# A change to a kernel

A Trainium2 kernel in raw Bass. Each change is traced through the code before it is run; then its result is given, and at the end why.

## The inputs

From the reference program:

~~~python
D_MODEL = 1024
BATCH = 1
SEQ = 512
DEPTH = 2
CHUNK = 64
N_A_LAYERS = DEPTH // 2
N_B_LAYERS = DEPTH - N_A_LAYERS
A_HEADS = 8
A_DQK = D_MODEL // 16
A_DV = D_MODEL // 8
A_QK = A_HEADS * A_DQK
A_V = A_HEADS * A_DV
A_IN = 2 * A_QK + 2 * A_V + 2 * A_HEADS
B_HEADS = 16
B_DH = D_MODEL // B_HEADS
B_DIM = B_HEADS * B_DH
LEFT_CHUNKS = 8
BAND = (LEFT_CHUNKS + 1) * CHUNK
MAX_REL = 256
N_REL = 2 * MAX_REL + 1
D_FF = -(-8 * D_MODEL // (3 * 256)) * 256
EPS = 1e-6
NEG_INIT = -1e30
DEPTH_2 = 1
HEAD_DIM = 64
DA_HEADS = 4
DA_QK = DA_HEADS * 2 * HEAD_DIM
DA_V = DA_HEADS * 2 * HEAD_DIM
NA_HEADS = 8
NA_W = NA_HEADS * HEAD_DIM
GRID_W = 64
NA_ROWS = 8
NA_COLS = 16
Q_BLOCK = 128
D_FF_2 = int(math.ceil(8 * D_MODEL / 3 / 256) * 256)
IN_COLS = 2 * DA_QK + DA_V + 3 * NA_W + 2 * D_MODEL
NEG = -1e30
_drawn_inputs = setup_inputs
def setup_inputs(seed=0):
    out = dict(first_inputs(seed))
    for name, value in second_inputs(seed + 1).items():
        if name != "x":
            out[name + "_2"] = value
    return out
def setup_inputs(seed=0):
    import zlib
    import numpy as np
    out = dict(_drawn_inputs(seed))
    spreads = {}
    factors = {'b_rel_bias': 3.807,
     'kv_norm_g': 3.245,
     'lambda_q1_2': 8.0,
     'subln_w_2': 3.631,
     'rpb_2': 4.007,
     'post_mix_w_2': 3.373,
     'pre_ffn_w_2': 3.435,
     'post_ffn_w_2': 4.84}
    for name, (base, spread) in spreads.items():
        noise = np.random.default_rng([zlib.crc32(name.encode()), seed]).standard_normal(out[name].shape)
        drawn = base * np.exp(spread * noise) if base else spread * noise
        out[name] = __import__('jax').numpy.asarray(drawn.astype(out[name].dtype))
    for name, factor in factors.items():
        out[name] = (out[name] * factor).astype(out[name].dtype)
    return out
~~~

## The kernel

This version passes the check below. Parts that the changes do not touch are left out, as marked.

~~~python
import math
from contextlib import ExitStack
import concourse.bass as bass
from concourse import mybir
F32 = mybir.dt.float32
F32R = mybir.dt.float32r
ACT = mybir.ActivationFunctionType
ALU = mybir.AluOpType
P = 128
S = 512
D = 1024
DT = D // P
TT = S // P
EPS = 1e-6
CHUNK = 64
A_HEADS, A_DQK, A_DV = 8, 64, 128
B_HEADS, DH = 16, 64
MAX_REL = 256
N_REL = 2 * MAX_REL + 1
DFF = 2816
HALVES = (12, 10)
DA_HEADS = 4
NA_HEADS, NA_ROWS, NA_COLS, GRID_W = 8, 8, 16, 64
NEG = -1e30
LN_EXP = "natural_log_exp_and_others"
LAMBDA_INIT = 0.8 - 0.6 * math.exp(0.0)
SCALE = DH ** -0.5
UP = 1.0 / SCALE
SLOT = 8 * 256
(MIX0, FFN0, KVN, MIX1, FFN1, FINAL, PREMIX, POSTMIX, PREFFN, POSTFFN) = (8 * i for i in range(10))
GHEAD, BGATE2, SUBLN, NGAIN = 80, 88, 104, 105
FINPRE = NGAIN
EXT = 640
RPW = 127
NRO = 14
class Stage:
    def __init__(self, name, kind, blocks, kt=DT):
        self.name, self.kind, self.blocks, self.kt = name, kind, blocks, kt
def plan():
    st = {}
    def add(name, kind, blocks, kt=DT, squares=False):
        st[name] = Stage(name, kind, blocks, kt)
        st[name].squares = squares
# ... lines 44 to 73 left out
        x.b0, x.h0, x.r0, x.s0 = b, h, r, s
# ... lines 75 to 82 left out
def weights_of(stage):
    return stage.kt * (P if stage.kind == "down" else 256)
class Stream:
    def __init__(self, st, names, rate):
        self.blocks = [(st[n], i) for n in names for i in range(st[n].blocks)]
        self.first = self.blocks[0][0].b0
        units = [(stage, i, u) for stage, i in self.blocks for u in range(stage.units)]
        assert sum(rate) == len(units), (sum(rate), len(units))
        self.steps, self.ended, n = [], [], 0
        for r in rate:
            mine = units[n:n + r]
            n += r
            self.steps.append(mine)
            self.ended.append([stage.b0 + i for stage, i, u in mine if u == stage.units - 1])
    def part(self, step, i, of):
        if step >= len(self.steps):
            return []
        mine = self.steps[step]
        return mine[len(mine) * i // of:len(mine) * (i + 1) // of]
    def step_of(self, b):
        return next((s for s, e in enumerate(self.ended) if b in e), -1)
    def splits(self, step):
        last = self.first + len(self.blocks)
        return [b + 2 for b in ([self.first - 1] if step == -1 else self.ended[step] if step < len(self.ended) else [])
                if b + 2 <= last]
A_PAIRS, A_PHASES = A_HEADS // 2, 5
A_RATE = [6, 9, 7, 7, 15, 7, 9, 7, 7, 16, 7, 9, 7, 7, 13, 6, 9, 7, 7, 14, 6, 5, 5]
B_STEPS = 4 * B_HEADS // 2
B_RATE = [8] * 6 + [6] * 16 + [5] * 10 + [7] * 2
C_STEPS, DA_STEPS = 4 * (DA_HEADS + NA_HEADS // 2), 4 * DA_HEADS
C_RATE = [6] * 24 + [7] * 8 + [4] * 2
C_SCORE0, C_TURN0, C_INV0, C_HEAD0 = 2 * B_STEPS, 2 * B_STEPS, B_STEPS, B_HEADS // 2
def c_turns(step):
    return C_TURN0 + step + max(0, step - DA_STEPS)
def c_inverses(step):
    return C_INV0 + 3 * min(step, DA_STEPS) + max(0, step - DA_STEPS)
def build(nc, x, a_w_in, a_b_gate, a_g_head, a_w_out, b_w_q, b_rel_bias, b_w_o, kv_norm_g, w_kv,
# ... lines 120 to 122 left out
    st = plan()
# ... lines 124 to 127 left out
    with ExitStack() as ctx:
        def sem(name):
            return ctx.enter_context(nc.semaphore(name))
        def sb(name, shape, dt=F32):
            return ctx.enter_context(nc.sbuf_tensor(name, shape, dt))
# ... lines 133 to 150 left out
        KB = 1024
        region_base = nc.sbuf_base
        sb("region", [P, 104 * KB // 4])
        def at(name, kb, shape, dt=F32):
            return nc.alloc_sbuf_tensor_at(name, shape, dt, offset=region_base + int(kb * KB))
# ... lines 156 to 171 left out
        qk = at("qk", 0, [P, DT, S])
# ... lines 173 to 200 left out
        bq = at("bq", 32, [P, 4, S])
        relb = at("relb", 40, [P, 2, 2, S])
        yh = at("yh", 0, [P, DT, S], F32R)
        yl = at("yl", 16, [P, DT, S], F32R)
        cva = at("cva", 16, [P, TT, 512])
        qkb = at("qkb", 24, [P, DT, S])
        cvb = at("cvb", 40, [P, TT, 512])
        absd = at("absd", 56, [P, 896])
        rpt = at("rpt", 72, [P, 2, 2, NRO, GRID_W])
        yah = at("yah", 88, [P, 4, S], F32R)
        yal = at("yal", 96, [P, 4, S], F32R)
        yaw = at("yaw", 96, [P, 4, S])
        ybh = at("ybh", 24, [P, 4, S], F32R)
        ybl = at("ybl", 32, [P, 4, S], F32R)
        za = at("za", 0, [P, DT, S])
        mgh = at("mgh", 48, [P, DT, S], F32R)
        mgl = at("mgl", 0, [P, DT, S], F32R)
        mixed = at("mixed", 88, [P, DT, S])
        psum = ctx.enter_context(nc.psum_tensor("psum", [P, 8, S], F32))
        ext_dram = nc.dram_tensor("ext_scratch", [B_HEADS, EXT], F32, kind="Internal").ap()
        rp_dram = nc.dram_tensor("rp_scratch", [NA_HEADS * 15, RPW], F32, kind="Internal").ap()
        w_loaded = [sem("w_loaded0"), sem("w_loaded1")]
        w_hi, w_lo = sem("w_hi"), sem("w_lo")
        mm_done = sem("mm_done")
        block_out = sem("block_out")
# ... lines 226 to 244 left out
        lam_step, lam_exp, lam_mm = sem("lam_step"), sem("lam_exp"), sem("lam_mm")
        o_step, o_ready = sem("o_step"), sem("o_ready")
        a_gn, a_floor, a_gm, a_s, a_d, a_mask, a_p = (
            sem(n) for n in ("a_gn", "a_floor", "a_gm", "a_s", "a_d", "a_mask", "a_p"))
        a_den, a_abs, a_max, a_lnd, a_r, a_hs, a_sq, a_ss, a_ln, a_t, a_f, a_y, a_hi, a_lo = (
            sem(n) for n in ("a_den", "a_abs", "a_max", "a_lnd", "a_r", "a_hs", "a_sq", "a_ss", "a_ln", "a_t", "a_f",
                             "a_y", "a_hi", "a_lo"))
        s_done, s_biased, s_exp, s_inv, s_prob = (sem(n) for n in ("s_done", "s_biased", "s_exp", "s_inv", "s_prob"))
        t_done, t_out, pv_done, y_hi, y_lo = (sem(n) for n in ("t_done", "t_out", "pv_done", "y_hi", "y_lo"))
        d_sq, d_ss, d_ln, d_rs, d_full, absd_ready, absd_scaled = (
            sem(n) for n in ("d_sq", "d_ss", "d_ln", "d_rs", "d_full", "absd_ready", "absd_scaled"))
        post_scaled, rt_done, rt_out, post_ready, tok_rs, ot_done, ot_out, stored = (
            sem(n) for n in ("post_scaled", "rt_done", "rt_out", "post_ready", "tok_rs", "ot_done", "ot_out", "stored"))
        EVENT = {"x": 0, "A_outB": 1, "down01": 2, "B_outB": 3, "down11": 4, "C_out": 5, "post_mix": 6, "down21": 7}
        SPLIT = {"x": (0, xh, xl, MIX0), "A_outB": (1, x2h, x2l, FFN0), "down01": (2, xh, xl, KVN),
                 "B_outB": (3, x2h, x2l, FFN1), "down11": (4, xh, xl, FINPRE), "post_mix": (5, xh, xl, PREFFN)}
        a_stream = Stream(st, a_names, A_RATE)
        b_stream = Stream(st, ["B_v0", "B_k1", "B_q1", "B_v1", "B_k2", "B_q2", "B_v2", "B_k3", "B_q3", "B_v3",
                               "B_outA"], B_RATE)
        c_stream = Stream(st, c_names, C_RATE)
        block = ctx.enter_context(nc.Block())
        def run_pairs(eng, stage_, step, start):
            n = stage_.blocks // 2 - 1
            if n - start > 1:
                with eng.Fori(start, n) as j:
                    step(j, 0)
                    step(j, 1)
            else:
                for j in range(start, n):
                    step(j, 0)
                    step(j, 1)
        @block.sync
        def _(sp):
            def sources(name, i):
                s = st[name]
                def cols(w, c, n):
                    return w[:, bass.ds(c, n)].rearrange("(k p) n -> p k n", p=P)
# ... lines 282 to 315 left out
                        dst = stage[:, par, r * P:(r + k) * P].rearrange("p (k n) -> p k n", k=k)
                        sp.dma_start(dst, w[:, bass.ds(c, P)].rearrange("(k p) n -> p k n", p=P)
                                     ).then_inc(w_loaded[par], 16)
                    return
                src, (k, n) = sources(name, b - s.b0)
                dst = stage[:, par, 0:2 * k * n].rearrange("p (a k n) -> p a k n", a=2, k=k)
                for a in range(2):
                    sp.dma_start(dst[:, a], src[a]).then_inc(w_loaded[par], 16)
            def load_neighbour_bias(p):
                if p < 2:
                    sp.wait_ge(mm_done, st["down11"].b0)
                else:
                    sp.wait_ge(s_biased, C_SCORE0 + 2 * (DA_STEPS + 4 * (p - 1)))
                for a in range(2):
                    for half in range(2):
                        src = bass.AP(rp_dram.tensor, (15 * (2 * p + a) + 1 - half) * RPW,
                                      [[1, GRID_W], [RPW, NRO], [1, GRID_W]])
                        sp.dma_start(rpt[64 * half:64 * half + 64, p % 2, a], src).then_inc(rpt_in[p % 2], 16)
            def load_pair_bias(p):
                if p < 2:
                    sp.wait_ge(mm_done, st["down01"].b0 + 8)
                else:
                    sp.wait_ge(s_biased, 8 * (p - 1))
                src = bass.AP(ext_dram.tensor, 2 * p * EXT, [[1, P], [EXT, 2], [1, S]])
                sp.dma_start(relb[:, p % 2], src).then_inc(relb_in[p % 2], 16)
            def load_one(s, name, i):
                load(s, name, (i // 2) if s.blocks > 1 else 0, (s.b0 + i) % 2)
            def load_b_stream():
                p = 2
                for m, (s, i) in enumerate(b_stream.blocks):
                    if s.name == "B_k1":
                        load_pair_bias(0)
                        load_pair_bias(1)
                    while p < B_HEADS // 2 and b_stream.step_of(s.b0 + i - 4) + 1 >= 4 * p - 4:
                        load_pair_bias(p)
                        p += 1
                    load_one(s, s.name, i)
            def load_c_stream():
                load_neighbour_bias(0)
                load_neighbour_bias(1)
                p = 2
                for s, i in c_stream.blocks:
                    while p < NA_HEADS // 2 and c_stream.step_of(s.b0 + i - 4) + 2 >= DA_STEPS + 4 * (p - 1):
                        load_neighbour_bias(p)
                        p += 1
                    load_one(s, s.name, i)
            def load_stage(name):
                s = st[name]
                if s.blocks == 1:
                    load_one(s, name, 0)
                    return
                with nc.sync.Fori(0, s.blocks // 2) as j:
                    load(s, name, j, 0)
                    load(s, name, j, 1)
# ... lines 370 to 406 left out
        def _(pool):
# ... lines 408 to 448 left out
            nc.gpsimd.iota(absd[:, :], pattern=[[2, 896]], base=-768, channel_multiplier=-2,
                           allow_small_or_imprecise_dtypes=True).then_inc(absd_ready, 1)
            pool.wait_ge(const, 13)
            for p in range(NA_HEADS // 2):
# ... lines 453 to 457 left out
        def _(act):
            def split(pair, b, par, n, merges=0):
                act.wait_ge(w_loaded[par], (pair + 1) * 32 + merges * 16)
                if not isinstance(b, int) or b >= 2:
                    act.wait_ge(mm_done, b - 1)
                nc.scalar.copy(wh[:, par, 0:n], stage[:, par, 0:n]).then_inc(w_hi, 1)
            def part_hi(which, t, src):
                n, hi, lo, gain = SPLIT[which]
                nc.scalar.activation(hi[:, bass.ds(t, 1), :], src, ACT.Identity,
                                     scale=gains[:, bass.ds(t + gain, 1)]).then_inc(n_hi, 1)
# ... lines 468 to 489 left out
            def epilogue(name, b, i, par):
                s = st[name]
                if s.kind == "up":
                    t = s.h0 + i
                    act.wait_ge(h_in, t + 1)
                    nc.scalar.activation(work[:, 1, :], work[:, 0, :], ACT.Sigmoid).then_inc(h_sig, 1)
                    act.wait_ge(h_full, t + 1)
                    nc.scalar.copy(hidh[:, bass.ds(i, 1), :], work[:, 2 + par:3 + par, :]).then_inc(h_hi, 1)
                elif s.squares:
                    outputs(name, b, i, par)
            def merge_epilogue(j, par):
                act.wait_ge(m_in, j + 1)
                nc.scalar.activation(work[:, 2 * par, :], work[:, 2 * par, :], ACT.Sigmoid,
                                     bias=gains[:, bass.ds(j + BGATE2 + DT, 1)]).then_inc(m_sig, 1)
                nc.scalar.activation(za[:, bass.ds(j, 1), :], za[:, bass.ds(j, 1), :], ACT.Sigmoid,
                                     bias=gains[:, bass.ds(j + BGATE2, 1)]).then_inc(m_sig, 1)
                act.wait_ge(m_sum, j + 1)
                nc.scalar.copy(mgh[:, bass.ds(j, 1), :], work[:, 2 * par + 1:2 * par + 2, :]).then_inc(m_hi, 1)
            def merges_before(s, j):
                if s.kind == "merge":
                    return j + 1
                return st["C_merge"].blocks // 2 if s.b0 > st["C_merge"].b0 else 0
            def linear(name, norm=None):
                s = st[name]
                def step(j, par):
                    b = s.b0 + 2 * j + par
                    split(s.b0 // 2 + j + par, b + 1, 1 - par, weights_of(s), merges_before(s, j + par))
                    if norm and isinstance(j, int) and j == par == 0:
                        norm()
                    finish(j, par)
                def finish(j, par):
                    if s.kind == "merge":
                        merge_epilogue(2 * j + par, par)
                    else:
                        epilogue(name, s.b0 + 2 * j + par, 2 * j + par, par)
# ... lines 525 to 533 left out
            def split_of(b):
                s = blocks[b]
                split(b // 2, b, b % 2, weights_of(s), merges_before(s, (b - s.b0) // 2))
            def gate_logarithm(b):
                c = int(blocks[b].name[3])
                z = og[:, 2 * c:2 * c + 2, :]
                act.wait_ge(block_out, b + 1)
                act.wait_ge(g_step, 11)
                act.wait_ge(o_ready, c)
                nc.scalar.activation(otmp[:, :, :], z, ACT.Abs).then_inc(o_step, 1)
                act.wait_ge(o_step, 3 * c + 1)
                nc.scalar.activation(otmp[:, :, :], otmp[:, :, :], ACT.Exp, scale=-1.0).then_inc(o_step, 1)
                act.wait_ge(o_step, 3 * c + 2)
                nc.scalar.activation(otmp[:, :, :], otmp[:, :, :], ACT.Ln, bias=1.0).then_inc(o_step, 1)
            def attention_a():
# ... lines 549 to 571 left out
                for s in range(len(A_RATE)):
# ... lines 573 to 587 left out
                    if j == 1 and p >= 1:
                        for a in range(2):
                            e = 2 * p - 2 + a
                            act.wait_ge(a_y, e + 1)
                            nc.scalar.copy(ygh[:, e, :], hs[:, a, :]).then_inc(a_hi, 1)
                    if j == 1 and p < A_PAIRS:
                        if p >= 1:
# ... lines 595 to 621 left out
            def attention_b():
# ... lines 623 to 630 left out
                for s in range(B_STEPS + 2):
# ... lines 632 to 649 left out
                    if s % TT == 1 and s > TT:
                        p = s // TT - 1
                        act.wait_ge(pv_done, p + 1)
                        nc.scalar.copy(yh[:, p, :], psum[:, 7, :]).then_inc(y_hi, 1)
                    for b in b_stream.splits(s):
                        split_of(b)
                linear("B_outB")
            def root(k):
                act.wait_ge(norm_sum, k + 1)
                nc.scalar.activation(rs[:, :], psum[:, 4, :], ACT.Sqrt, bias=eps[:, 0:1]).then_inc(norm_root, 1)
            def feed_forward(f):
                def norm():
                    root((1, 3, 6)[f])
                    nc.scalar.preload_act_table(ACT.Sigmoid)
                linear(f"up{f}0", norm)
                linear(f"down{f}0")
                if f == 2:
                    for i in range(2 * TT):
                        t, a = divmod(i, 2)
                        act.wait_ge(rt_done, i + 1)
                        nc.scalar.copy(result[:, t, 512 * a:512 * a + 512], psum[:, 4 + i % 2, :]).then_inc(rt_out, 1)
                linear(f"up{f}1")
                nc.scalar.preload_act_table(ACT.Sqrt)
                linear(f"down{f}1")
            def rows_of_rs(n):
                act.wait_ge(rst_t, n + 1)
                nc.scalar.copy(rst[:, :, :], psum[:, 6, 0:TT * 8].rearrange("p (t h) -> p t h", t=TT)).then_inc(rst_ready, 1)
            def attention_c():
                first = st["C_qa0"].b0
                split_of(first + 1)
                root(4)
                act.wait_ge(fin_step, 2)
                nc.scalar.activation(work[:, 0, :], work[:, 0, :], ACT.Sqrt, bias=eps[:, 0:1]).then_inc(fin_root, 1)
                split_of(first + 2)
                split_of(first + 3)
                rows_of_rs(2)
                nc.scalar.preload_act_table_set(LN_EXP)
                for b in c_stream.splits(-1):
                    split_of(b)
                for s in range(C_STEPS + 2):
                    if s < C_STEPS:
                        for a in range(2):
                            g = C_SCORE0 + 2 * s + a
                            row = work[:, g % 4, :]
                            act.wait_ge(s_biased, g + 1)
                            nc.scalar.activation(row, row, ACT.Exp, bias=rowmax[:, g:g + 1], scale=-1.0,
                                                 accum_out=rowsum[:, g:g + 1]).then_inc(s_exp, 1)
                    n, part = divmod(s, TT)
                    head = n - 1
                    if 0 <= head < DA_HEADS and part == 2:
                        act.wait_ge(d_ss, head + 1)
                        nc.scalar.activation(ss[:, :], psum[:, 6, :], ACT.Ln, bias=eps[:, 1:2]).then_inc(d_ln, 1)
                        act.wait_ge(d_ln, head + 1)
                        nc.scalar.activation(ss[:, :], ss[:, :], ACT.Exp, scale=-0.5).then_inc(d_rs, 1)
                    if 0 <= head < DA_HEADS and part == 3:
                        act.wait_ge(d_full, head + 1)
                        nc.scalar.copy(yah[:, head, :], yaw[:, head, :]).then_inc(y_hi, 1)
                    u = s - 1
                    if 0 <= u < C_STEPS:
                        qt = u % TT
                        if qt == 0 and u:
                            act.wait_ge(pv_done, C_HEAD0 + u // TT)
                        for a in range(1 if u < DA_STEPS else 2):
                            act.wait_ge(t_done, c_turns(u) + a + 1)
                            nc.scalar.copy(pt[:, a, :, qt * P:(qt + 1) * P],
                                           psum[:, 6, :].rearrange("p (k q) -> p k q", q=P)).then_inc(t_out, 1)
                    if part == 1 and head >= 0:
                        act.wait_ge(pv_done, C_HEAD0 + head + 1)
                        if head < DA_HEADS:
                            nc.scalar.activation(ss[:, :], psum[:, 7, :], ACT.Square).then_inc(d_sq, 1)
                        else:
                            nc.scalar.copy(ybh[:, head - DA_HEADS, :], psum[:, 7, :]).then_inc(y_hi, 1)
                    for b in c_stream.splits(s):
                        split_of(b)
                nc.scalar.preload_act_table(ACT.Sigmoid)
                linear("C_merge")
            for t in range(2):
                act.wait_ge(xt_done, t + 1)
                nc.scalar.copy(res[:, t, :], psum[:, 4 + t, :]).then_inc(xt_out, 1)
            act.wait_ge(gain_t, 1)
            nc.scalar.copy(gains[:, 0:NGAIN], psum[:, 7, 0:NGAIN]).then_inc(gain_out, 1)
            act.wait_ge(gate_in, 16)
            nc.scalar.copy(wgh[:, :, :], wg[:, :, :]).then_inc(wg_hi, 1)
            act.wait_ge(lam_step, 2)
            nc.scalar.activation(lam[0:1, 2:4], lam[0:1, 0:2], ACT.Exp).then_inc(lam_exp, 1)
            for t in range(DT):
                if t >= 2:
                    act.wait_ge(xt_done, t + 1)
                    nc.scalar.copy(res[:, t, :], psum[:, 4 + t % 2, :]).then_inc(xt_out, 1)
                act.wait_ge(xt_out, t + 1)
                if t == 0:
# ... lines 741 to 766 left out
        def _(dve):
            vec = nc.vector
            def split(b, par, n):
                dve.wait_ge(w_hi, b + 1)
                vec.tensor_tensor(wl[:, par, 0:n], stage[:, par, 0:n], wh[:, par, 0:n].bitcast(F32),
                                  ALU.subtract).then_inc(w_lo, 1)
            def add_square(event, t, buf):
                dve.wait_ge(tile_sq, t + 8 * event + 1)
                dve.wait_ge(ss_zero, event + 1)
                if not isinstance(t, int) or 8 * event + t:
                    dve.wait_ge(ss_added, t + 8 * event)
                vec.tensor_tensor(ss[:, :], ss[:, :], work[:, buf, :], ALU.add).then_inc(ss_added, 1)
            def part_lo(which, t, src):
                n, hi, lo, gain = SPLIT[which]
                dve.wait_ge(n_hi, t + DT * n + 1)
                vec.scalar_tensor_tensor(out=lo[:, bass.ds(t, 1), :], in0=src, scalar=gains[:, bass.ds(t + gain, 1)],
                                         in1=hi[:, bass.ds(t, 1), :].bitcast(F32),
                                         op0=ALU.mult, op1=ALU.subtract).then_inc(n_lo, 1)
            def outputs(name, i, par, two):
                for a in range(2 if two else 1):
# ... lines 787 to 789 left out
                    if name == "down01":
                        dve.wait_ge(q_hi, t + 1)
                        vec.scalar_tensor_tensor(out=x2l[:, bass.ds(t, 1), :], in0=res[:, bass.ds(t, 1), :],
                                                 scalar=gains[:, bass.ds(t + MIX1, 1)],
                                                 in1=x2h[:, bass.ds(t, 1), :].bitcast(F32),
                                                 op0=ALU.mult, op1=ALU.subtract).then_inc(q_lo, 1)
                    add_square(EVENT[name], t, 2 * par + a if two else par)
                    if name == "down11":
# ... lines 798 to 800 left out
            def epilogue(name, b, i, par):
# ... lines 802 to 805 left out
                if name[:3] in ("A_q", "A_k"):
                    t = 2 * int(name[3]) + 4 * "qk".index(name[2])
                    vec.tensor_tensor(qk[:, t:t + 2], ps, both, ALU.mult).then_inc(block_out, 1)
                elif name[:3] in ("C_q", "C_k"):
                    t = 2 * int(name[4]) + 4 * "qk".index(name[2])
                    dst = (qk if name[3] == "a" else qkb)[:, t:t + 2]
                    vec.tensor_tensor(dst, ps, both, ALU.mult).then_inc(block_out, 1)
                elif name[:3] == "C_v":
                    dve.wait_ge(rst_ready, 3)
                    c = int(name[4])
                    dst = (cva if name[3] == "a" else cvb)[:, :, c * 256:c * 256 + 256]
                    vec.tensor_tensor(dst, ps.rearrange("p a (t n) -> p (a t) n", n=256),
                                      rst[:, :, 0:1].to_broadcast([P, TT, 256]), ALU.mult).then_inc(block_out, 1)
                elif name[:3] in ("A_v", "B_v"):
                    dve.wait_ge(rst_ready, 1 + "AB".index(name[0]))
# ... lines 821 to 882 left out
                def step(j, par):
                    split(s.b0 + 2 * j + par + 1, 1 - par, weights_of(s))
                    if norm and isinstance(j, int) and j == par == 0:
                        norm()
                    finish(j, par)
                def finish(j, par):
                    b = s.b0 + 2 * j + par
                    if s.kind == "merge":
                        merge_epilogue(b, 2 * j + par, par)
                    else:
                        epilogue(name, b, 2 * j + par, par)
# ... lines 894 to 902 left out
            def split_of(b):
                split(b, b % 2, weights_of(blocks[b]))
            def epilogue_of(b):
                s = blocks[b]
                epilogue(s.name, b, b - s.b0, b % 2)
            def gate_finish(b):
                c = int(blocks[b].name[3])
                z = og[:, 2 * c:2 * c + 2, :]
                dve.wait_ge(o_step, 3 * c + 3)
                vec.scalar_tensor_tensor(out=z, in0=z, scalar=0.0, in1=otmp[:, :, :],
                                         op0=ALU.min, op1=ALU.subtract).then_inc(o_ready, 1)
            def attention_a():
# ... lines 915 to 949 left out
                for s in range(len(A_RATE) + 1):
                    p, j = divmod(s, A_PHASES)
                    def blocks_of_phase():
                        if s >= 1:
                            for b in a_stream.ended[s - 1]:
                                epilogue_of(b)
                        for b in a_stream.splits(s - 1):
                            split_of(b)
                        if s >= 2:
                            for b in a_stream.ended[s - 2]:
                                if blocks[b].kind == "gate":
                                    gate_finish(b)
                    def probabilities(t):
                        for a in range(2):
                            g, n = 8 * p + 2 * t + a, S - t * P
                            c = 2 * P if t == 3 else 0
                            dve.wait_ge(a_s, 8 * p + 8 if t >= 2 else g + 1)
                            dve.wait_ge(a_mask, g + 1)
                            row = pt[:, a, t, 0:n]
                            vec.scalar_tensor_tensor(out=row, in0=psum[:, 4 + a, c:c + n], scalar=SCALE, in1=row,
                                                     op0=ALU.mult, op1=ALU.mult).then_inc(a_p, 1)
# ... lines 971 to 977 left out
                    if j == 1 and p >= 1:
                        for a in range(2):
                            e = 2 * p - 2 + a
                            dve.wait_ge(a_hi, e + 1)
                            vec.tensor_tensor(ygl[:, e, :], hs[:, a, :], ygh[:, e, :].bitcast(F32),
                                              ALU.subtract).then_inc(a_lo, 1)
                    if p < A_PAIRS and j in (2, 3):
                        for t in ((), (), (1,), (2, 3))[j]:
# ... lines 986 to 1004 left out
            def attention_b():
# ... lines 1006 to 1011 left out
                for s in range(B_STEPS + 3):
                    p, qt = divmod(s, TT)
                    n = (qt + 1) * P
                    if s < B_STEPS:
                        if qt == 0:
                            dve.wait_ge(relb_ready, p + 1)
                        for a in range(2):
                            g = 2 * s + a
                            dve.wait_ge(s_done, g + 1)
                            if g >= 4:
                                dve.wait_ge(t_done, g - 3)
# ... lines 1023 to 1025 left out
                    if qt == 2 and p >= 1:
                        dve.wait_ge(y_hi, p)
                        vec.tensor_tensor(yl[:, p - 1, :], psum[:, 7, :], yh[:, p - 1, :].bitcast(F32),
                                          ALU.subtract).then_inc(y_lo, 1)
                    if 1 <= s <= len(b_stream.ended):
                        for b in b_stream.ended[s - 1]:
# ... lines 1032 to 1043 left out
            def norm_scale(k):
                dve.wait_ge(norm_root, k + 1)
                vec.reciprocal(rs[:, :], rs[:, :]).then_inc(norm_rs, 1)
                if k != 4:
                    vec.memset(ss[:, :], 0.0).then_inc(ss_zero, 1)
                dve.wait_ge(norm_rs, k + 1)
            def feed_forward(f):
                linear(f"up{f}0", lambda: norm_scale((1, 3, 6)[f]))
                linear(f"down{f}0")
                linear(f"up{f}1")
                if f == 1:
                    vec.memset(ss2[:, :], 0.0).then_inc(ss2_added, 1)
                linear(f"down{f}1")
# ... lines 1057 to 1064 left out
                dve.wait_ge(fin_root, 1)
                vec.reciprocal(w, w).then_inc(fin_step, 1)
                dve.wait_ge(fin_step, 4)
                vec.tensor_tensor(rs[:, :], rs[:, :], w, ALU.mult).then_inc(fin_step, 1)
                dve.wait_ge(fin_step, 5)
            def final_residual():
                for t in range(DT):
                    vec.scalar_tensor_tensor(out=res[:, t, :], in0=res[:, t, :], scalar=gains[:, FINAL + t:FINAL + t + 1],
                                             in1=ss2[:, :], op0=ALU.mult, op1=ALU.mult).then_inc(fin_res, 1)
            def attention_c():
                first = st["C_qa0"].b0
                split_of(first + 1)
                both_norms(lambda: split_of(first + 2))
                epilogue_of(first)
                epilogue_of(first + 1)
                split_of(first + 3)
                dve.wait_ge(absd_ready, 1)
                vec.scalar_tensor_tensor(out=absd[:, :], in0=absd[:, :], scalar=-1.0, in1=absd[:, :],
                                         op0=ALU.mult, op1=ALU.min).then_inc(absd_scaled, 1)
                final_residual()
                epilogue_of(first + 2)
                for s in range(C_STEPS + 3):
                    n, qt = divmod(s, TT)
                    head = n - 1
                    if s < C_STEPS:
                        if s < DA_STEPS:
                            dve.wait_ge(absd_scaled, n + 1)
                        elif qt == 0:
                            dve.wait_ge(rpt_ready, n - DA_HEADS + 1)
                        for a in range(2):
                            g = C_SCORE0 + 2 * s + a
# ... lines 1096 to 1099 left out
                            else:
# ... lines 1101 to 1103 left out
                                turned = min(c_turns(s - 2) + a + 1, c_turns(s - 1))
                            dve.wait_ge(s_done, g + 1)
                            if s >= 2:
                                dve.wait_ge(t_done, turned)
                            vec.tensor_tensor_reduce(row, scores, bias, -SCALE, 3e38, ALU.add, ALU.min,
                                                     rowmax[:, g:g + 1]).then_inc(s_biased, 1)
                        if s < DA_STEPS - 1 and qt == TT - 1:
                            dve.wait_ge(s_biased, C_SCORE0 + 2 * (s + 1))
                            vec.tensor_scalar(absd[:, :], absd[:, :], 0.25, None, ALU.mult).then_inc(absd_scaled, 1)
                    if qt == 3 and 0 <= head < DA_HEADS:
# ... lines 1114 to 1117 left out
                    if qt == 0 and 1 <= head <= DA_HEADS:
                        dve.wait_ge(y_hi, C_HEAD0 + head)
                        vec.tensor_tensor(yal[:, head - 1, :], yaw[:, head - 1, :],
                                          yah[:, head - 1, :].bitcast(F32), ALU.subtract).then_inc(y_lo, 1)
                    if qt == 2 and head >= DA_HEADS:
                        dve.wait_ge(y_hi, C_HEAD0 + head + 1)
                        vec.tensor_tensor(ybl[:, head - DA_HEADS, :], psum[:, 7, :],
                                          ybh[:, head - DA_HEADS, :].bitcast(F32), ALU.subtract).then_inc(y_lo, 1)
                    if 1 <= s <= len(c_stream.ended):
                        for b in c_stream.ended[s - 1]:
                            epilogue_of(b)
                    for b in c_stream.splits(s - 1):
                        split_of(b)
                    if s < C_STEPS:
                        g, i = C_SCORE0 + 2 * s, c_inverses(s)
                        rows = [work[:, (g + a) % 4, :] for a in range(2)]
                        dve.wait_ge(s_exp, g + 2)
                        vec.reciprocal(rowinv[:, g:g + 2], rowsum[:, g:g + 2]).then_inc(s_inv, 1)
                        dve.wait_ge(s_inv, i + 1)
                        if s < DA_STEPS:
                            vec.tensor_scalar(rowinv[:, g + 1:g + 2], rowinv[:, g + 1:g + 2], lam[:, 5:6], None,
                                              ALU.mult).then_inc(s_inv, 1)
                            vec.tensor_scalar(rows[0], rows[0], rowinv[:, g:g + 1], None, ALU.mult).then_inc(s_inv, 1)
                            dve.wait_ge(s_inv, i + 3)
                            vec.scalar_tensor_tensor(out=rows[0], in0=rows[1], scalar=rowinv[:, g + 1:g + 2],
                                                     in1=rows[0], op0=ALU.mult, op1=ALU.add).then_inc(s_prob, 1)
                        else:
                            for a in range(2):
# ... lines 1146 to 1159 left out
            dve.wait_ge(wg_hi, 1)
            vec.tensor_tensor(wgl[:, :, :], wg[:, :, :], wgh[:, :, :].bitcast(F32), ALU.subtract).then_inc(wg_lo, 1)
            for i in range(2):
                vec.tensor_tensor_reduce(lrow[0:1, 2 * i, :], lrow[0:1, 2 * i, :], lrow[0:1, 2 * i + 1, :], 1.0, 0.0,
                                         ALU.mult, ALU.add, lam[0:1, i:i + 1]).then_inc(lam_step, 1)
            dve.wait_ge(lam_exp, 1)
            vec.tensor_tensor(lam[0:1, 4:5], lam[0:1, 3:4], lam[0:1, 2:3], ALU.subtract).then_inc(lam_step, 1)
            dve.wait_ge(lam_step, 3)
            vec.tensor_scalar(lam[0:1, 4:5], lam[0:1, 4:5], -LAMBDA_INIT, None, ALU.add).then_inc(lam_step, 1)
# ... lines 1169 to 1214 left out
        def _(pe):
            mm = nc.tensor.matmul
            def three(out, a_hi, a_lo, b_hi, b_lo, start, stop):
                mm(out, a_hi, b_lo, start=start, stop=False)
                mm(out, a_lo, b_hi, start=False, stop=False)
                return mm(out, a_hi, b_hi, start=False, stop=stop)
            def ready(name):
                if name[:2] == "up":
                    return n_lo, DT * {"0": 1, "1": 3, "2": 5}[name[2]]
                if name[:4] == "down":
                    return h_lo, st["up" + name[4:]].h0
                return {"A_q0": (n_lo, 0), "A_outB": (a_lo, 6), "B_k0": (n_lo, DT * 2), "B_q0": (q_lo, 0), "B_outB": (y_lo, 6),
                        "C_qa0": (n_lo, DT * 4), "C_out": (m_lo, 0)}[name]
# ... lines 1228 to 1299 left out
            def units_of(stream, step, i, of):
                for s, j, u in stream.part(step, i, of):
                    unit(s, j, u)
            def attention_a():
# ... lines 1304 to 1314 left out
                for s in range(len(A_RATE)):
                    p, j = divmod(s, A_PHASES)
                    def scores(t):
                        g, n = 8 * p + 2 * t, S - t * P
                        c = 2 * P if t == 3 else 0
                        for a in range(2):
                            rows = slice(A_DQK * a, A_DQK * a + A_DQK)
                            mm(psum[:, 4 + a, c:c + n], qk[rows, 4 + p, t * P:(t + 1) * P], qk[rows, p, t * P:S],
                               start=True, stop=True).then_inc(a_s, 1)
                    if p < A_PAIRS:
                        if j == 0:
# ... lines 1326 to 1335 left out
                        if j == 1:
# ... lines 1337 to 1340 left out
                            if p % 2 == 0:
                                pe.wait_ge(block_out, st[f"A_k{p // 2}"].b0 + 1)
                            if p >= 1:
                                pe.wait_ge(a_ln, 2 * p)
# ... lines 1345 to 1352 left out
                        if j == 4:
                            pe.wait_ge(a_p, 8 * p + 8)
                            pe.wait_ge(block_out, st[f"A_v{p}"].b0 + 1)
                            for a in range(2):
                                for t in range(TT):
# ... lines 1358 to 1363 left out
                    if j == 0 and p >= 1:
                        pe.wait_ge(a_abs, 2 * p)
                        for a in range(2):
                            pe.wait_ge(a_sq, 2 * p - 1 + a)
                            mm(psum[:, 5 - a, :], ones[:, :], hq[:, a, :], start=True, stop=True).then_inc(a_ss, 1)
                    units_of(a_stream, s, 0, 1)
                linear("A_outB")
            def attention_b():
# ... lines 1372 to 1376 left out
                for s in range(B_STEPS + 2):
                    p, qt = divmod(s, TT)
                    if s < B_STEPS:
                        n = (qt + 1) * P
                        if qt == 0 and p % 2 == 0:
                            pe.wait_ge(block_out, st[f"B_q{p // 2}"].b0 + 1)
                        pe.wait_ge(s_biased, 2 * s)
                        for a in range(2):
                            rows = slice(DH * a, DH * a + DH)
                            mm(psum[:, 4 + a, 0:n], bq[rows, p % 4, qt * P:(qt + 1) * P], bk[rows, p, 0:n],
                               start=True, stop=True).then_inc(s_done, 1)
                    if qt == 1 and p >= 1:
                        pe.wait_ge(t_out, 8 * p)
                        pe.wait_ge(y_lo, p - 1)
                        if p % 2:
                            pe.wait_ge(block_out, st[f"B_v{p // 2}"].b0 + 1)
                        for k in range(TT):
                            for a in range(2):
# ... lines 1395 to 1412 left out
            def attention_c():
                first = st["C_qa0"].b0
                multiply("C_qa0", first, 0, True)
                norm_total(4)
                multiply("C_ka0", first + 1, 1, False)
                turn_rs(2)
                multiply("C_va0", first + 2, 0, False)
                pe.wait_ge(rst_ready, 3)
                for s in range(C_STEPS + 2):
                    n, qt = divmod(s, TT)
                    head = n - 1
                    if s < C_STEPS:
                        if qt == 0 and n % 2 == 0:
                            pe.wait_ge(block_out, st["C_k" + ("a0", "a1", "b0", "b1")[n // 2]].b0 + 1)
                        if s:
                            pe.wait_ge(s_biased, C_SCORE0 + 2 * s)
                        t = qk if s < DA_STEPS else qkb
                        for a in range(2):
                            rows = slice(DH * a, DH * a + DH)
                            mm(psum[:, 4 + a, :], t[rows, n % 4, qt * P:(qt + 1) * P], t[rows, 4 + n % 4, :],
                               start=True, stop=True).then_inc(s_done, 1)
                    if head >= 0 and qt == 1:
                        pe.wait_ge(t_out, c_turns(TT * n))
                        pe.wait_ge(y_lo, C_HEAD0 + head)
                        pe.wait_ge(block_out, st["C_v" + ("a0", "a1", "b0", "b1")[head // 2]].b0 + 1)
                        for k in range(TT):
                            if head < DA_HEADS:
                                last = mm(psum[:, 7, :], cva[:, k, head * P:(head + 1) * P], pt[:, 0, k, :],
                                          start=(k == 0), stop=(k == TT - 1))
                            else:
                                for a in range(2):
                                    c = (head - DA_HEADS) * P + DH * a
                                    last = mm(psum[DH * a:DH * a + DH, 7, :], cvb[:, k, c:c + DH], pt[:, a, k, :],
                                              start=(k == 0), stop=(k == TT - 1))
                        last.then_inc(pv_done, 1)
                    if 0 <= head < DA_HEADS and qt == 2:
                        pe.wait_ge(d_sq, head + 1)
                        pe.wait_ge(t_out, c_turns(s - 1))
                        mm(psum[:, 6, :], ones[:, :], ss[:, :], start=True, stop=True).then_inc(d_ss, 1)
                    units_of(c_stream, s, 0, 3)
                    u = s - 1
                    for a in range(2):
                        if 0 <= u < C_STEPS and (a == 0 or u >= DA_STEPS):
                            i = c_turns(u) + a
                            pe.wait_ge(s_prob, i + 1)
                            pe.wait_ge(t_out, i)
                            if a == 0 and 0 <= head < DA_HEADS and qt == 2:
                                pe.wait_ge(d_ln, head + 1)
                            row = work[:, (C_SCORE0 + 2 * u + a) % 4, :]
                            for k in range(TT):
                                last = nc.tensor.transpose(psum[:, 6, k * P:(k + 1) * P], row[:, k * P:(k + 1) * P],
                                                           ident[:, :])
                            last.then_inc(t_done, 1)
                        units_of(c_stream, s, a + 1, 3)
                merge(st["C_merge"].b0, 0, True)
                merge(st["C_merge"].b0 + 1, 1)
                with nc.tensor.Fori(1, st["C_merge"].blocks // 2) as j:
                    merge(st["C_merge"].b0 + 2 * j, 0)
                    merge(st["C_merge"].b0 + 2 * j + 1, 1)
            def merge(b, par, first=False):
                pe.wait_ge(w_lo, b + 1)
                pe.wait_ge(block_out, b - 1)
                k = 0
                for bank, inh, inl, kt in ((0, xh, xl, DT), (1, yah, yal, 4), (2, ybh, ybl, 4)):
                    if first and bank == 2:
                        pe.wait_ge(block_out, b)
                        pe.wait_ge(y_lo, C_HEAD0 + DA_HEADS + NA_HEADS // 2)
                    for i in range(kt):
                        last = three(psum[:, 4 * par + bank, :], wh[:, par, k * P:(k + 1) * P],
# ... lines 1482 to 1497 left out
            def norm_total(k):
                pe.wait_ge(ss_added, 8 * (k + 1))
                if k == 4:
                    pe.wait_ge(ss2_added, DT + 1)
                    mm(psum[:, 5, :], ones[:, :], ss2[:, :], start=True, stop=True)
                mm(psum[:, 4, :], ones[:, :], ss[:, :], start=True, stop=True).then_inc(norm_sum, 1)
            def turn(tensor, i, bank):
                t, a = divmod(i, 2)
                for k in range(4):
                    last = nc.tensor.transpose(psum[:, bank, k * P:(k + 1) * P],
                                               tensor[:, 4 * a + k, t * P:(t + 1) * P], ident[:, :])
                return last
            def feed_forward(f):
                linear(f"up{f}0", (1, 3, 6)[f])
                linear(f"down{f}0")
                if f == 2:
                    for i in range(2 * TT):
                        if i >= 2:
                            pe.wait_ge(rt_out, i - 1)
                        turn(res, i, 4 + i % 2).then_inc(rt_done, 1)
                linear(f"up{f}1")
                linear(f"down{f}1")
            def turn_rs(n):
                if n == 2:
                    pe.wait_ge(fin_step, 5)
                else:
                    pe.wait_ge(norm_rs, (1, 3)[n])
                for t in range(TT):
                    last = nc.tensor.transpose(psum[:, 6, t * 8:(t + 1) * 8], rs[0:8, t * P:(t + 1) * P], ident[0:8, 0:8])
                last.then_inc(rst_t, 1)
# ... lines 1528 to 1565 left out
_INS = ["x", "a_w_in", "a_b_gate", "a_g_head", "a_w_out", "b_w_q", "b_rel_bias", "b_w_o", "kv_norm_g", "w_kv",
# ... lines 1567 to 1570 left out
def kernel(**inputs):
# ... lines 1572 to 1576 left out
    for name in _INS:
        a = _np.ascontiguousarray(inputs[name])
        arrays[f"in_{name}_dram"] = a
        args.append(nc.dram_tensor(f"in_{name}_dram", a.shape, mybir.dt.from_np(a.dtype), kind="ExternalInput").ap())
    args.append(nc.dram_tensor("out_dram", (1, S, D), F32, kind="ExternalOutput").ap())
# ... lines 1582 to 1585 left out
~~~

## The check

Each version is built for the chip and then run in the instruction-level simulator with its race detector on. The run must end, and the outputs must be finite and agree with the reference within bounds. A version can fail by a data race, a semaphore race, a deadlock, NaN or inf, wrong values, a read of memory that it has not written, or a refusal by the build. The simulator fills memory that was never written with NaN and refuses most reads of bytes that still belong to an earlier tile. The race detector takes semaphore waits and drains, with what follows from them, as order. Queue order serves between TensorE's matmuls and transposes, except in the row-tile case below; on another engine it does not order a compute instruction's write after an earlier compute instruction's read, whatever the distance. It also counts as data races, when nothing orders them, two engines on one PSUM bank and 32-partition quadrant, reads included; two matmuls from different row tiles of one tiling mode into one bank and quadrant; and two Pool instructions in which different Q7 cores both read or both write the same 16 partitions, the cores being counted from each operand's start partition. A wait on an engine's compute instruction covers its earlier compute instructions. Most reads of SBUF or PSUM bytes last written under another tensor's name are refused, padding included.

## Change 1, to the kernel above

~~~diff
--- before.py
+++ after.py
@@ -207,6 +207,8 @@
         cvb = at("cvb", 40, [P, TT, 512])
         absd = at("absd", 56, [P, 896])
         rpt = at("rpt", 72, [P, 2, 2, NRO, GRID_W])
+        qka = at("qka", 79, [P, 4, S], F32R)
+        qkn = at("qkn", 0, [P, 4, S], F32R)
         yah = at("yah", 88, [P, 4, S], F32R)
         yal = at("yal", 96, [P, 4, S], F32R)
         yaw = at("yaw", 96, [P, 4, S])
@@ -251,6 +253,7 @@
                              "a_y", "a_hi", "a_lo"))
         s_done, s_biased, s_exp, s_inv, s_prob = (sem(n) for n in ("s_done", "s_biased", "s_exp", "s_inv", "s_prob"))
         t_done, t_out, pv_done, y_hi, y_lo = (sem(n) for n in ("t_done", "t_out", "pv_done", "y_hi", "y_lo"))
+        c_hi, c_lo = sem("c_hi"), sem("c_lo")
         d_sq, d_ss, d_ln, d_rs, d_full, absd_ready, absd_scaled = (
             sem(n) for n in ("d_sq", "d_ss", "d_ln", "d_rs", "d_full", "absd_ready", "absd_scaled"))
         post_scaled, rt_done, rt_out, post_ready, tok_rs, ot_done, ot_out, stored = (
@@ -322,7 +325,7 @@
                 for a in range(2):
                     sp.dma_start(dst[:, a], src[a]).then_inc(w_loaded[par], 16)
             def load_neighbour_bias(p):
-                if p < 2:
+                if p == 0:
                     sp.wait_ge(mm_done, st["down11"].b0)
                 else:
                     sp.wait_ge(s_biased, C_SCORE0 + 2 * (DA_STEPS + 4 * (p - 1)))
@@ -352,8 +355,7 @@
                     load_one(s, s.name, i)
             def load_c_stream():
                 load_neighbour_bias(0)
-                load_neighbour_bias(1)
-                p = 2
+                p = 1
                 for s, i in c_stream.blocks:
                     while p < NA_HEADS // 2 and c_stream.step_of(s.b0 + i - 4) + 2 >= DA_STEPS + 4 * (p - 1):
                         load_neighbour_bias(p)
@@ -674,6 +676,15 @@
             def rows_of_rs(n):
                 act.wait_ge(rst_t, n + 1)
                 nc.scalar.copy(rst[:, :, :], psum[:, 6, 0:TT * 8].rearrange("p (t h) -> p t h", t=TT)).then_inc(rst_ready, 1)
+            def heads_hi(n):
+                t, d = (qk, qka) if n < DA_HEADS else (qkb, qkn)
+                act.wait_ge(block_out, st["C_k" + ("a0", "a1", "b0", "b1")[n // 2]].b0 + 1)
+                if n:
+                    act.wait_ge(s_done, C_SCORE0 + 8 * n)
+                if n == DA_HEADS:
+                    act.wait_ge(c_lo, 2 * DA_HEADS)
+                nc.scalar.copy(d[:, 0, :], t[:, n % 4, :]).then_inc(c_hi, 1)
+                nc.scalar.copy(d[:, 1, :], t[:, 4 + n % 4, :]).then_inc(c_hi, 1)
             def attention_c():
                 first = st["C_qa0"].b0
                 split_of(first + 1)
@@ -684,6 +695,7 @@
                 split_of(first + 3)
                 rows_of_rs(2)
                 nc.scalar.preload_act_table_set(LN_EXP)
+                heads_hi(0)
                 for b in c_stream.splits(-1):
                     split_of(b)
                 for s in range(C_STEPS + 2):
@@ -719,6 +731,8 @@
                             nc.scalar.activation(ss[:, :], psum[:, 7, :], ACT.Square).then_inc(d_sq, 1)
                         else:
                             nc.scalar.copy(ybh[:, head - DA_HEADS, :], psum[:, 7, :]).then_inc(y_hi, 1)
+                    if part == 3 and s + 1 < C_STEPS:
+                        heads_hi(n + 1)
                     for b in c_stream.splits(s):
                         split_of(b)
                 nc.scalar.preload_act_table(ACT.Sigmoid)
@@ -1071,6 +1085,12 @@
                 for t in range(DT):
                     vec.scalar_tensor_tensor(out=res[:, t, :], in0=res[:, t, :], scalar=gains[:, FINAL + t:FINAL + t + 1],
                                              in1=ss2[:, :], op0=ALU.mult, op1=ALU.mult).then_inc(fin_res, 1)
+            def heads_lo(n):
+                t, d = (qk, qka) if n < DA_HEADS else (qkb, qkn)
+                for i in range(2):
+                    dve.wait_ge(c_hi, 2 * n + i + 1)
+                    vec.tensor_tensor(d[:, 2 + i, :], t[:, 4 * i + n % 4, :], d[:, i, :].bitcast(F32),
+                                      ALU.subtract).then_inc(c_lo, 1)
             def attention_c():
                 first = st["C_qa0"].b0
                 split_of(first + 1)
@@ -1078,6 +1098,7 @@
                 epilogue_of(first)
                 epilogue_of(first + 1)
                 split_of(first + 3)
+                heads_lo(0)
                 dve.wait_ge(absd_ready, 1)
                 vec.scalar_tensor_tensor(out=absd[:, :], in0=absd[:, :], scalar=-1.0, in1=absd[:, :],
                                          op0=ALU.mult, op1=ALU.min).then_inc(absd_scaled, 1)
@@ -1128,6 +1149,8 @@
                             epilogue_of(b)
                     for b in c_stream.splits(s - 1):
                         split_of(b)
+                    if qt == TT - 1 and s + 1 < C_STEPS:
+                        heads_lo(n + 1)
                     if s < C_STEPS:
                         g, i = C_SCORE0 + 2 * s, c_inverses(s)
                         rows = [work[:, (g + a) % 4, :] for a in range(2)]
@@ -1422,15 +1445,18 @@
                     n, qt = divmod(s, TT)
                     head = n - 1
                     if s < C_STEPS:
-                        if qt == 0 and n % 2 == 0:
-                            pe.wait_ge(block_out, st["C_k" + ("a0", "a1", "b0", "b1")[n // 2]].b0 + 1)
+                        if qt == 0:
+                            pe.wait_ge(c_lo, 2 * (n + 1))
                         if s:
                             pe.wait_ge(s_biased, C_SCORE0 + 2 * s)
-                        t = qk if s < DA_STEPS else qkb
-                        for a in range(2):
-                            rows = slice(DH * a, DH * a + DH)
-                            mm(psum[:, 4 + a, :], t[rows, n % 4, qt * P:(qt + 1) * P], t[rows, 4 + n % 4, :],
-                               start=True, stop=True).then_inc(s_done, 1)
+                        d = qka if s < DA_STEPS else qkn
+                        for part, (i, j) in enumerate(((0, 3), (2, 1), (0, 1))):
+                            for a in range(2):
+                                rows = slice(DH * a, DH * a + DH)
+                                last = mm(psum[:, 4 + a, :], d[rows, i, qt * P:(qt + 1) * P], d[rows, j, :],
+                                          start=(part == 0), stop=(part == 2))
+                                if part == 2:
+                                    last.then_inc(s_done, 1)
                     if head >= 0 and qt == 1:
                         pe.wait_ge(t_out, c_turns(TT * n))
                         pe.wait_ge(y_lo, C_HEAD0 + head)
~~~

### Trace

1. The diff, in order.
 - New names `qka` (79 KB) and `qkn` (0 KB), each `[P, 4, S]` F32R, 8 KiB.
 - New semaphores `c_hi`, `c_lo`.
 - `load_neighbour_bias`: the early load is now only p=0; `load_c_stream` starts its loop at p=1.
 - ScalarE `heads_hi(n)`: before `c_stream.splits(-1)` and at `part == 3`.
 - VectorE `heads_lo(n)`: after `split_of(first + 3)` and at `qt == TT - 1`.
 - PE scores: the `block_out` wait becomes a `c_lo` wait; one matmul becomes three, into banks 4 and 5.

2. Bytes. `rpt` is 2·2·14·64·4 = 14336 bytes, so 72 to 86 KB; one p%2 slot is 7168 bytes. Slot 0 is 72..79 and slot 1 is 79..86. `qka` is 79..87, so it shares bytes only with slot 1, plus 1 KB before `yah` at 88. `qkn` 0..8 covers `qk[:, 0:4]`, the DA queries. The region does not grow. Lines 156-171 and 173-200 hold other aliases that are left out. Earlier users of 79..86 had to be finished by `mm_done >= down11.b0`, since the old p=1 load wrote there; the tenant of 86..87 is not printed.

3. Does the p=1 bias land on `qka` while it is in use? The load waits `s_biased >= C_SCORE0 + 2*DA_STEPS` = 64+32 = 96, which is all 16 DA steps. VectorE gives that after `dve.wait_ge(s_done, g + 1)`, so every PE read of `qka` is complete. PE had waited `c_lo >= 8`, and VectorE had waited `c_hi >= 8`, so the writers are covered too. Heads 4 to 7 use `qkn`, hence nothing reads `qka` under the DMA's bytes afterwards.

4. Can that later load hang SP? With p=1 the trigger is `step_of(b-4) + 2 >= 16`, so a block ended at step 14 or later. The preceding load belonged to a block whose b-4 ended by step 13, so SP reaches the bias without needing anything past about step 14. The split that frees the stage for block b comes at VectorE step 15 or later, after step 15's bias instructions, so waiting for 96 holds nothing up. The bias is first needed at s=20 (`rpt_ready >= 2`). p=2 asks for 104 (through step 19) by the same arithmetic as before. The Pool body (453-457) is partly unseen; its order p=0,1,2,3 is unchanged.

5. Who fills the operands? `heads_hi(0)` waits for `block_out` of `C_ka0` = first+2, which VectorE gives in `epilogue_of(first + 1)`, ahead of `heads_lo(0)`. The old PE wait on the K block stood for both Q and K, so Q comes earlier. ScalarE writes `d[:, 0]` = Q hi and `d[:, 1]` = K hi; VectorE writes `d[:, 2]` from `t[:, n%4]` and `d[:, 3]` from `t[:, 4 + n%4]`, waiting `c_hi` 2n+1 and 2n+2. PE waits `c_lo >= 2(n+1)`: 2 at n=0, 8 at n=3, 16 at n=7. All four slots are written under the name read.

6. Is head n still being read when n+1 is written? At s=4n+3 the call is `heads_hi(n+1)`, with `s_done >= 64 + 8(n+1)`: 72 after step 3, 120 after step 27. Each step increments twice, so these are exactly that head's scores. The increment sits on part 2, the last matmul for each bank; MATMULs complete in program order, so parts 0 and 1 are finished as well. VectorE's overwrite of `d[:, 2]` follows through `c_hi`, and its earlier read of `d[:, 0]` is covered by PE's wait on `c_lo`.

7. The switch to `qkn` overwrites `qk[:, 0:4]`. At n=4, `act.wait_ge(c_lo, 2 * DA_HEADS)` needs 8, meaning `heads_lo(0..3)` are done; those waited on `c_hi` 8, so ScalarE's own reads of `qk` are complete too. VectorE's writes to `qkn[:, 2:4]` come after `c_hi` 9 and 10, which follow that wait. PE no longer reads `qk`. The later `za` at 0 comes in the merge, after the last scores.

8. `ybh` at 24 and `ybl` at 32 overlap `qkb`. `ybh[:, 0]` is written at s=21 over `qkb[:, 0]`, last read by head 4's calls at s=15; `pv_done` follows PE's `c_lo` wait. `ybl[:, 0]` at s=22 covers `qkb[:, 4]`, also head 4. Head 7 is read at s=27, from slots 3 and 7, which are overwritten only after head 7's PV. Every overlap goes slot by slot, so none is early.

9. Do the earlier waits form a cycle? Take s=7, `heads_hi(2)`. It needs `C_ka1`'s epilogue. The old PE waited for it before step 8's scores, and VectorE takes those scores first at step 8; therefore the passing code had that epilogue at VectorE step 7 or before. At step 7 VectorE's epilogues and `splits(6)` precede `heads_lo(2)`. ScalarE first takes `t_done` for u=6, which needs PE step 7 and step 6's `s_prob`, already given; `d_full` is also earlier on VectorE. Only then does `heads_hi` run, followed by `heads_lo`, then PE step 8. At s=15 the order is the same for `C_kb0`. At s=31 `s + 1 < C_STEPS` is false on both engines, which leaves calls 0 to 7. No cycle appears.

10. PE operands. Row slices 0..63 and 64..127 write banks 4 and 5 respectively, so different row tiles never meet in one bank. Interleaving a=0 and a=1 leaves each bank one open group: `start` on part 0 only, which by the Trainium skill's PSUM page clears that bank's bits alone. The pairs (0,3), (2,1), (0,1) are hi·lo, lo·hi, hi·hi, the order of `three`. The moving width is 512, one bank. PE's next write to the banks still waits on `s_biased >= 64 + 2s`. At s=0, `c_lo >= 2` also covers ScalarE's and VectorE's earlier reads of banks 4 and 5.

11. Rounding: ScalarE writes an F32R copy, VectorE subtracts with `bitcast(F32)`, just as for `wh` and `wl`. The dropped lo·lo term is tiny. Partitions all start at 0 and both VectorE inputs are in one quadrant, so that hang rule is not met. The copies add no table set of concern, since copy appears in every set.

12. Weighing. No fault follows from the printed lines. The riskiest new access is `qka` over `rpt` slot 1, closed by the p=1 load's wait on `s_biased` 96; next is `qkn` over `qk`, closed by `act.wait_ge(c_lo, 2 * DA_HEADS)`. What remains is the unseen tenant of 86..87 KB. The forecast is that the version passes.

Verdict before the run: it passes the check (chance of passing: 84 in 100).

### Result

The version failed with a data race.

~~~text
RaceCondition: Single-core race (core 0)
WRITE(qkn_104) without proper synchronization with prior op WRITE(za_110) which is DVE instruction #1126, but this WRITE is only synchronized with DVE instructions through #1125.
Prior Instruction I-5580 : DVE TensorTensor wait:S[mm_done]>=129 out=[dt.float32@za_110_set:[[4096, 128], [1, 1024]]] in=[dt.float32@psum_set:[[4096, 128], [1, 1024]], dt.float32@rs_set:[[512, 128], [0, 2], [1, 512]]] op=AluOpType.mult  update:S[block_out]++1
Current Instruction I-2776 : ACT TensorCopy wait:S[s_done]>=120 out=[dt.float32r@qkn_104_set:[[2048, 128], [1, 512]]] in=[dt.float32@qkb_99_set+1536:[[4096, 128], [1, 512]]]  update:S[c_hi]++1
~~~

## Trying a fix

ScalarE's write of `qkn` races with VectorE's write of `za[:, 0:2]`. ScalarE's instruction reads `qkb` at +1536, slot 3, and waits `s_done` 120: `heads_hi(7)`, s=27. VectorE's, waiting `mm_done` 129, follows step 27's bias. `C_RATE` sums to 208, likely 13 blocks of 16 units; likely four fill `za`, ending at units 160, 176, 192, 208, steps 26, 28, 30, 33. Their epilogues fall at VectorE steps 27, 29, 31, 34, before the merge, contrary to step 7. The change's `qkn` at 0 covers `za[:, 0:4]`, so a wait would only destroy gate data. `qkn` needs bytes free through step 31's scores. At 8 it covers `za[:, 4:8]`, first written at step 31 after `s_done` 128, and the retired `qk[:, 4:8]`.

~~~diff
--- before.py
+++ after.py
@@ -209,5 +209,5 @@
         rpt = at("rpt", 72, [P, 2, 2, NRO, GRID_W])
         qka = at("qka", 79, [P, 4, S], F32R)
-        qkn = at("qkn", 0, [P, 4, S], F32R)
+        qkn = at("qkn", 8, [P, 4, S], F32R)
         yah = at("yah", 88, [P, 4, S], F32R)
         yal = at("yal", 96, [P, 4, S], F32R)
~~~

`za[:, 0:4]` no longer meets `qkn`. At step 31 VectorE's bias waits for the last scores, covering PE's reads and, through `c_lo` 16, both writers before `za[:, 4:6]`. `c_lo` 8 still retires all `qk` reads before `qkn` begins, keys included. The region does not grow. The risk is the left-out order of the `za` blocks, though the reported step agrees with the count, and a later hidden fault. Chance of passing: 87 in 100.

The patched version passed the check.

The run bears out the cause: moving `qkn` alone passed (not run on a chip), which cures the fault, adds no wait and gives up no part of the change. It does not show the block order itself; that, marked likely, was a guess at left-out lines that the reported step supports. "A wait would only destroy gate data" fits a wait in ScalarE. Holding the gate epilogue for the last scores would stall, as VectorE's later biases queue behind it.

## Why change 1 failed

The deciding rule is the check's: two engines' writes to the same bytes need semaphore order. Before the change no printed line wrote the bytes of `qk[:, 0:4]` between the first four heads' scores and the gate epilogues that fill `za`, and VectorE's `s_done` waits put those scores ahead of the gate epilogues.

The results on a chip would be wrong too (not run): either write order destroys live `za` or `qkn` data. The count also puts `za[:, 2:4]` over the low parts in step 29, before steps 30 and 31 read them.

The trace in hindsight. The trace's forecast was wrong. Step 7 failed: "The later `za` at 0 comes in the merge, after the last scores." It was assumed that `za`'s first writer sits in the merge.

The printed code says otherwise. `merge` fills three banks, from `xh`, `yah` and `ybh`, so only one gate product comes from `xh`. `merge_epilogue` nevertheless applies two sigmoids, one of them in place on `za`. The other gate must therefore be produced earlier; the run's message shows a block epilogue doing so within the stream.

Step 12 repeated the error by closing `qkn` with the `c_lo` wait, which protects only the old reads of `qk`, and by ranking the 86 to 87 KB tenant as the remaining doubt. The patched version leaves that tenant as it was and passes.

To carry over. When a new buffer is laid over a dead one, check the next tenant's first write as well as the old tenant's last read; if a consumer works in place on that tenant, find which earlier block fills it and in which step.
